# A change to a kernel

A Trainium2 kernel in raw Bass for eight cores. Each change is traced through the code before it is run; then its result is given, and at the end why.

## The inputs

From the reference program:

~~~python
D_MODEL = 1024
BATCH = 8
SEQ = 2048
DEPTH = 2
GRID_W = 64
CTX_LEN = 256
RET_HEADS = 4
RET_DIM = 64
RET_W = RET_HEADS * RET_DIM
RET_CHUNK = 128
MLA_HEADS = 8
MLA_NOPE = 64
MLA_ROPE = 32
MLA_V = 64
MLA_Q_RANK = 256
MLA_KV_RANK = 128
MLA_W = MLA_HEADS * MLA_V
POOL_GROUPS = 4
POOL_WINDOWS = (2, 4, 8, 16)
POOL_W = D_MODEL - RET_W - MLA_W
POOL_GDIM = POOL_W // POOL_GROUPS
MIX_W = RET_W + MLA_W + POOL_W
IN_SIZES = (RET_W, RET_W, RET_W, RET_W, MLA_Q_RANK, MLA_KV_RANK, MLA_ROPE, POOL_W)
IN_W = sum(IN_SIZES)
D_FF = 4 * D_MODEL
Q_BLOCK = 128
ROPE_BASE = 10000.0
EPS = 1e-6
def setup_inputs(seed: int = 0) -> dict:
    key = jax.random.key(seed)
    ks = jax.random.split(key, 20)
    f32 = jnp.float32
    def nrm(k, shape, fan_in):
        return jax.random.normal(k, shape, f32) * (fan_in ** -0.5)
    def gain(k, shape):
        return 1.0 + 0.02 * jax.random.normal(k, shape, f32)
    base = 1.0 - 2.0 ** (-5.0 - jnp.arange(RET_HEADS, dtype=f32))
    logit = jnp.log(base) - jnp.log1p(-base)
    ret_decay_logit = jnp.broadcast_to(logit, (DEPTH, 2, RET_HEADS)) + 0.1 * jax.random.normal(ks[12], (DEPTH, 2, RET_HEADS), f32)
    return {
        "x": jax.random.normal(ks[0], (BATCH, SEQ, D_MODEL), f32),
        "c": jax.random.normal(ks[1], (BATCH, D_MODEL), f32),
        "ctx": jax.random.normal(ks[2], (BATCH, CTX_LEN, D_MODEL), f32),
        "c_ctx": jax.random.normal(ks[3], (D_MODEL,), f32),
        "w_ada": nrm(ks[4], (DEPTH, D_MODEL, 6 * D_MODEL), D_MODEL),
        "b_ada": 0.01 * jax.random.normal(ks[5], (DEPTH, 6 * D_MODEL), f32),
        "norm_mix": gain(ks[6], (DEPTH, D_MODEL)),
        "w_in": nrm(ks[7], (DEPTH, D_MODEL, IN_W), D_MODEL),
        "q_norm": gain(ks[8], (DEPTH, MLA_Q_RANK)),
        "w_uq": nrm(ks[9], (DEPTH, MLA_Q_RANK, MLA_HEADS * (MLA_NOPE + MLA_ROPE)), MLA_Q_RANK),
        "kv_norm": gain(ks[10], (DEPTH, MLA_KV_RANK)),
        "w_ukv": nrm(ks[11], (DEPTH, MLA_KV_RANK, MLA_HEADS * (MLA_NOPE + MLA_V)), MLA_KV_RANK),
        "ret_decay_logit": ret_decay_logit,
        "w_pool": nrm(ks[13], (DEPTH, POOL_GROUPS, POOL_GDIM, POOL_GDIM), POOL_GDIM),
        "pool_scale": 1.0 + 0.1 * jax.random.normal(ks[14], (DEPTH, POOL_W), f32),
        "w_out": nrm(ks[15], (DEPTH, MIX_W, D_MODEL), MIX_W),
        "norm_mlp": gain(ks[16], (DEPTH, D_MODEL)),
        "w_ff1": nrm(ks[17], (DEPTH, D_MODEL, D_FF), D_MODEL),
        "w_ff2": nrm(ks[18], (DEPTH, D_FF, D_MODEL), D_FF),
        "norm_final": gain(ks[19], (D_MODEL,)),
    }
~~~

## The kernel

This version passes the check below. Parts that the changes do not touch are left out, as marked.

~~~python
import numpy as np
from contextlib import ExitStack
import concourse.bass as bass
import concourse.mybir as mybir
from concourse.bass_utils import run_bass_kernel_spmd
F32 = mybir.dt.float32
BF16 = mybir.dt.bfloat16
ALU = mybir.AluOpType
AF = mybir.ActivationFunctionType
AX = mybir.AxisListType
D = 1024
T = 2304
NT = 18
BLK = [(0, 256), (256, 512), (768, 512), (1280, 512), (1792, 512)]
EPS = 1e-6
SCALE_MLA = 96.0 ** -0.5
B_ORDER = [1, 0] + list(range(17, 1, -1))
class Sig:
# ... lines 19 to 21 left out
    def at(self, *key):
        return (self.sem, 0) if Sig.counting else (self.sem, self.n[key])
    def tick(self, *key):
        if Sig.counting:
            assert key not in self.n, key
            self.total += self.step
            self.n[key] = self.total
        else:
            self.told += self.step
            assert self.n[key] == self.told, (key, self.n[key], self.told)
        return self.sem, self.step
class Counting:
    def wait_ge(self, *a, **k):
        return self
    then_inc = matmul = transpose = activation = tensor_tensor = tensor_scalar = tensor_copy = wait_ge
    scalar_tensor_tensor = reduce_sum = reciprocal = memset = affine_select = dma_start = drain = wait_ge
class Arena:
    def __init__(self, nc, base, limit):
        self.nc, self.off, self.limit, self.n = nc, base, limit, 0
    def alloc(self, name, shape, dt, off=None):
        sz = 2 if dt == BF16 else 4
        for s in shape[1:]:
            sz *= s
        sz = (sz + 63) // 64 * 64
        if off is None:
            off = self.off
            self.off += sz
        assert off + sz <= self.limit, "SBUF overflow: %s needs %d at %d" % (name, sz, off)
        self.n += 1
        return self.nc.alloc_sbuf_tensor_at("%s_%d" % (name, self.n), list(shape), dt, offset=off)
# ... lines 52 to 55 left out
def qblocks(l):
    return [0, 1, 2, 3, 4] if l == 0 else [1, 2, 3, 4]
# ... lines 58 to 61 left out
def att_steps(l):
# ... lines 63 to 69 left out
    for qi, bi in enumerate(order):
        jobs = [(bi, h, p) for h in range(8) for p in range(npair(bi))]
# ... lines 72 to 87 left out
def build_nc():
# ... lines 89 to 93 left out
    w_ada_d = din("w_ada", [2, D, 6144])
# ... lines 95 to 120 left out
    def bank(b, p0, p1, c0, c1):
        if b < 4:
            o = 512 * (b % 2)
            return ps2[b // 2][p0:p1, o + c0:o + c1]
        if b < 7:
            return ps1[b - 4][p0:p1, c0:c1]
        return psT32[p0:p1, c0:c1]
    ar = Arena(nc, 16512, 229344)
    X = ar.alloc("X", [128, 8, T], F32)
    H_OFF = ar.off
    H = ar.alloc("H", [128, 8, T], BF16)
    ident = ar.alloc("ident", [128, 128], BF16)
    ones = ar.alloc("ones", [128, 128], BF16)
# ... lines 134 to 140 left out
    A12 = [ar.alloc("A1", [128, 2, 8, 2], F32), ar.alloc("A2", [128, 2, 8, 2], F32)]
    AF_ = ar.alloc("AFin", [128, 8], F32)
# ... lines 143 to 146 left out
    lg = ar.alloc("lg", [128, 2, 2, 4], F32)
    lg2 = ar.alloc("lg2", [128, 2, 2, 2], F32)
    ones2 = ar.alloc("ones2", [128, 128], BF16)
    ecol = ar.alloc("ecol", [128, 2], F32)
    small = ar.alloc("small", [128, 64], F32)
    epsb = ar.alloc("epsb", [128, 4], F32)
    base = ar.off
# ... lines 154 to 160 stand in the diff
    Wg = ar.alloc("Wg", [128, 8, 256], BF16)
    Wout_r = ar.alloc("Wout_r", [128, 2, 1024], BF16)
    rope = [ar.alloc("rope", [128, 2, 512], F32) for _ in range(2)]
    kr = ar.alloc("kr", [128, 2, T], BF16)
    vbt = ar.alloc("vbt", [128, NT, 256], BF16)
    Wvf = ar.alloc("Wvf", [128, 8, 256], F32, off=ar.off)
    Sbf = ar.alloc("Sbf", [128, NT, 2, 2, 64], BF16)
    t1f = [ar.alloc("t1f", [128, 512], F32) for _ in range(2)]
    t2f = [ar.alloc("t2f", [128, 512], F32) for _ in range(2)]
# ... lines 170 to 174 left out
    Sf = [ar.alloc("Sf", [128, 2, 64], F32) for _ in range(4)]
    r1 = ar.off
# ... lines 177 to 180 left out
    vw = [ar.alloc("vw", [128, 512], BF16) for _ in range(4)]
# ... lines 182 to 184 left out
    ar.off = r1
    qr = [ar.alloc("qr", [128, 2, 512], BF16) for _ in range(2)]
    qd = [ar.alloc("qd", [128, 2, 512], BF16) for _ in range(2)]
    sqr = ar.alloc("sqr", [128, 2, 512], BF16)
    mixr = [ar.alloc("mixr", [128, 2, 512], BF16) for _ in range(2)]
    SD = [ar.alloc("SD", [128, 2, 2, 2, 128], BF16) for _ in range(2)]
# ... lines 191 to 193 left out
    ar.off = base
# ... lines 195 to 199 left out
    pooledT = [ar.alloc("pooledT", [64, 4, 128], BF16) for _ in range(2)]
    mixp = [ar.alloc("mixp", [64, 4, 512], BF16) for _ in range(2)]
    QRING = 10
    ar.off = base
    cqn = ar.alloc("cqn", [128, 2, T], BF16)
    ckvn = ar.alloc("ckvn", [128, T], BF16)
    rden = ar.alloc("rden", [128, 512], F32, off=ar.off)
    kpe96 = ar.alloc("kpe96", [128, T], BF16)
    rq = [ar.alloc("rq", [128, 2, 512], F32) for _ in range(2)]
# ... lines 209 to 211 left out
    qpe = ar.alloc("qpe", [128, 2, 512], BF16, off=ar.off)
    Wukv = ar.alloc("Wukv", [128, 1024], BF16)
    Wout_m = ar.alloc("Wout_m", [128, 4, 1024], BF16)
    m1 = ar.off
    Wm1 = ar.alloc("Wm1", [128, 8, 416], BF16)
    Wm2 = ar.alloc("Wm2", [128, 8, 96], BF16)
    sqc = [ar.alloc("sqc", [128, 3, 512], BF16) for _ in range(2)]
    rsc = [ar.alloc("rsc", [128, 2, 512], F32) for _ in range(2)]
    ar.off = m1
    kTm = ar.alloc("kTm", [128, 8, T], BF16, off=H_OFF)
    vaug = ar.alloc("vaug", [128, NT, 4, 192], BF16)
    qTh = [ar.alloc("qTh", [128, 512], BF16) for _ in range(QRING)]
    PT = [ar.alloc("PT", [128, 1024], BF16) for _ in range(3)]
    mixm = [ar.alloc("mixm", [128, 4, 512], BF16) for _ in range(2)]
    ar.off = base
    W1 = [ar.alloc("W1", [128, 8, 512], BF16) for _ in range(3)]
# ... lines 228 to 234 stand in the diff
    x_in = [sig("x_in%d" % c, 16) for c in range(8)]
    const_in = sig("const_in", 16)
    wada_in = [sig("wada_in%d" % i, 16) for i in range(2)]
    wk_in, wq_in, wg_in, woutr_in = sig("wk_in", 16), sig("wq_in", 16), sig("wg_in", 16), sig("woutr_in", 16)
    wvf_in, rtab_in, rope_in = sig("wvf_in", 16), sig("rtab_in", 16), [sig("rope_in%d" % i, 16) for i in range(2)]
    wu_in, wpl_in, woutp_in, bands_in = sig("wu_in", 16), sig("wpl_in", 16), sig("woutp_in", 16), sig("bands_in", 16)
    wm1_in, wm2_in = sig("wm1_in", 16), sig("wm2_in", 16)
    ang_in = [sig("angles_in%d" % i, 16) for i in range(2)]
    wuq_in, wukv_in, woutm_in = sig("wuq_in", 16), sig("wukv_in", 16), sig("woutm_in", 16)
    w1_in = [sig("w1_in%d" % i, 16) for i in range(3)]
    w2_in = [sig("w2_in%d" % i, 16) for i in range(3)]
    out_done = [sig("out_done%d" % i, 16) for i in range(4)]
    consts_set = sig("consts_set")
    small_act, small_dve = sig("small_act"), sig("small_dve")
    ada_mm, mod_set, a_set = sig("ada_mm"), sig("mod_set"), sig("a_set")
    sq_done, ss_done, ln_done, rs_done = sig("sq_done"), sig("ss_done"), sig("ln_done"), sig("rs_done")
    tf_done, h_done = sig("tf_done"), sig("h_done")
# ... lines 252 to 260 left out
    ff1_done, relu_done, h1_done, ff2_done, x2_done = (sig("ff1_done"), sig("relu_done"), sig("h1_done"),
                                                       sig("ff2_done"), sig("x2_done"))
    ost_done = sig("ost_done")
    stage_end = {e: sig("stage_" + e) for e in ("pe", "act", "dve", "pool", "sp")}
    ADA = [(0, j) for j in range(6)] + [(1, j) for j in range(6)]
    adai = {k: i for i, k in enumerate(ADA)}
    NORMS = [(0, 0, range(5)), (0, 1, range(5)), (1, 0, range(5)), (1, 1, range(1, 5)), (2, 0, range(1, 5))]
    norm_blocks = {(l, p): list(b) for l, p, b in NORMS}
    def stage_over(e, name, l, stage):
        e.drain().then_inc(*stage_end[name].tick(l, stage))
        for other in stage_end:
            if other != name:
                e.wait_ge(*stage_end[other].at(l, stage))
    def mod(l, vi, c, w):
        return modT[:, l, vi * 8 + c, w:w + 1]
    def xblk(c, bi):
        t0, n = BLK[bi]
        return X[:, c, t0:t0 + n]
    def xupdate(dve, l, gvi, oc, bi, b):
        n = BLK[bi][1]
        return dve.scalar_tensor_tensor(out=xblk(oc, bi), in0=bank(b, 0, 128, 0, n), scalar=mod(l, gvi, oc, int(bi == 0)),
                                        in1=xblk(oc, bi), op0=ALU.mult, op1=ALU.add)
    def sp_setup(sp):
        for c in range(8):
            sp.dma_start(out=X[:, c, :], in_=xT_d[c * 128:(c + 1) * 128, :]).then_inc(*x_in[c].tick())
        sp.dma_start(out=cc[:, :, :], in_=cc_d.rearrange("p (k w) -> p k w", w=2)).then_inc(*const_in.tick(0))
        sp.dma_start(out=bT[:, :, :], in_=b_ada_d.rearrange("p (l m) -> p l m", l=2)).then_inc(*const_in.tick(1))
        sp.dma_start(out=gmix[:, :, :], in_=gmix_d.rearrange("p (l c) -> p l c", l=2)).then_inc(*const_in.tick(2))
        sp.dma_start(out=gmlp[:, :, :], in_=gmlp_d.rearrange("p (l c) -> p l c", l=2)).then_inc(*const_in.tick(3))
        sp.dma_start(out=gfin[:, :], in_=gfin_d).then_inc(*const_in.tick(4))
        sp.dma_start(out=qn[:, :, :], in_=qn_d.rearrange("p (l c) -> p l c", l=2)).then_inc(*const_in.tick(5))
        sp.dma_start(out=kvn[:, :], in_=kvn_d).then_inc(*const_in.tick(6))
        sp.dma_start(out=psc[:, :, :], in_=psc_d.rearrange("p (l g) -> p l g", l=2)).then_inc(*const_in.tick(7))
        sp.dma_start(out=lgt[:, :], in_=logit_d).then_inc(*const_in.tick(8))
        sp.dma_start(out=ecol[:, :], in_=ecol_d).then_inc(*const_in.tick(9))
        sp.dma_start(out=small[:, 32:34], in_=ecol_d).then_inc(*const_in.tick(10))
    def pool_setup(pool):
# ... lines 298 to 301 left out
        pool.memset(ones[:, :], 1.0).then_inc(*consts_set.tick(2))
        pool.memset(epsb[:, 0:1], 1024.0 * EPS).then_inc(*consts_set.tick(3))
        pool.memset(epsb[:, 1:2], EPS).then_inc(*consts_set.tick(4))
        pool.memset(epsb[:, 2:3], 1.0).then_inc(*consts_set.tick(5))
        pool.memset(epsb[:, 3:4], 0.0).then_inc(*consts_set.tick(6))
    def act_setup(act):
        act.wait_ge(*const_in.at(10))
        act.wait_ge(*consts_set.at(6))
        act.activation(out=small[:, 0:16], in_=cc[:, :, :].rearrange("p k w -> p (k w)"), func=AF.Exp,
                       scale=-1.0).then_inc(*small_act.tick("c"))
        act.activation(out=small[:, 16:32], in_=lgt[:, :], func=AF.Exp, scale=-1.0).then_inc(*small_act.tick("lg0"))
        act.wait_ge(*small_act.at("lg0"))
        act.activation(out=small[:, 16:32], in_=small[:, 16:32], func=AF.Ln,
                       bias=epsb[:, 2:3]).then_inc(*small_act.tick("lg1"))
        act.wait_ge(*small_dve.at("lg"))
    def dve_setup(dve):
        dve.memset(ones2[:, :], 0.0).then_inc(*small_dve.tick("z2"))
        dve.wait_ge(*small_dve.at("z2"))
# ... lines 320 to 323 left out
        dve.tensor_scalar(out=small[:, 0:16], in0=small[:, 0:16], scalar1=1.0, scalar2=None,
                          op0=ALU.add).then_inc(*small_dve.tick("c1"))
        dve.wait_ge(*small_dve.at("c1"))
        dve.reciprocal(out=small[:, 0:16], in_=small[:, 0:16]).then_inc(*small_dve.tick("c2"))
        dve.wait_ge(*small_dve.at("c2"))
        dve.tensor_tensor(out=silc[:, :, :].rearrange("p k w -> p (k w)"), in0=cc[:, :, :].rearrange("p k w -> p (k w)"),
                          in1=small[:, 0:16], op=ALU.mult).then_inc(*small_dve.tick("silc"))
        dve.wait_ge(*small_act.at("lg1"))
        dve.tensor_scalar(out=lg[:, :, :, :].rearrange("p l d h -> p (l d h)"), in0=small[:, 16:32], scalar1=-1.0,
                          scalar2=None, op0=ALU.mult).then_inc(*small_dve.tick("lg0"))
        dve.wait_ge(*small_dve.at("lg0"))
        by_pair = lg[:, :, :, :].rearrange("p l d (a b) -> p l d a b", b=2)
        dve.tensor_copy(out=lg2[0:64, :, :, :], in_=by_pair[0:64, :, :, :, 0])
        dve.tensor_copy(out=lg2[64:128, :, :, :], in_=by_pair[64:128, :, :, :, 1]).then_inc(*small_dve.tick("lg"))
        dve.tensor_scalar(out=AF_[:, :], in0=gfin[:, :], scalar1=32.0, scalar2=None,
# ... lines 339 to 345 stand in the diff
            pool.wait_ge(*ada_mm.at(*ADA[i - 2]))
        pool.dma_start(out=wada_slot(l, j)[:, :, :],
                       in_=w_ada_d[l].rearrange("(k p) n -> p k n", p=128)[:, :, j * 1024:(j + 1) * 1024]
                       ).then_inc(*wada_in[i % 2].tick(l, j))
    def pe_ada(pe, l, j):
        i = adai[l, j]
        pe.wait_ge(*wada_in[i % 2].at(l, j))
        if i == 0:
            pe.wait_ge(*small_dve.at("silc"))
        else:
            pe.wait_ge(*mod_set.at(*ADA[i - 1]))
        slot = wada_slot(l, j)
        for m in range(8):
            for k in range(8):
                ins = pe.matmul(bank(6, 0, 128, m * 2, m * 2 + 2), slot[:, k, m * 128:(m + 1) * 128], silc[:, k, :],
                                start=k == 0, stop=k == 7)
        ins.then_inc(*ada_mm.tick(l, j))
    def dve_ada(dve, l, j):
        dve.wait_ge(*ada_mm.at(l, j))
        dve.tensor_tensor(out=modT[:, l, j * 8:(j + 1) * 8, :],
                          in0=bank(6, 0, 128, 0, 16).rearrange("p (m w) -> p m w", w=2),
                          in1=bc(bT[:, l, j * 8:(j + 1) * 8], 2, [128, 8, 2]), op=ALU.add).then_inc(*mod_set.tick(l, j))
    def dve_ada_scale(dve, l, which):
        A, g, vi = A12[which], (gmix, gmlp)[which], (1, 4)[which]
        dve.wait_ge(*mod_set.at(l, vi))
        dve.tensor_scalar(out=A[:, l, :, :], in0=modT[:, l, vi * 8:(vi + 1) * 8, :], scalar1=1.0, scalar2=32.0,
                          op0=ALU.add, op1=ALU.mult).then_inc(*a_set.tick(l, which, 0))
        dve.wait_ge(*a_set.at(l, which, 0))
        dve.tensor_tensor(out=A[:, l, :, :], in0=A[:, l, :, :], in1=bc(g[:, l, :], 2, [128, 8, 2]),
                          op=ALU.mult).then_inc(*a_set.tick(l, which, 1))
    def pe_norm(pe, l, p):
        bs = norm_blocks[l, p]
        for i, bi in enumerate(bs):
            n = BLK[bi][1]
            pe.wait_ge(*sq_done.at(l, p, bi))
            if i >= 2:
                pe.wait_ge(*ln_done.at(l, p, bs[i - 2]))
            for c in range(8):
                ins = pe.matmul(bank(i % 2, 0, 128, 0, n), ones[:, :], n_sq[i % 2][:, c, 0:n], start=c == 0, stop=c == 7)
            ins.then_inc(*ss_done.tick(l, p, bi))
    def act_norm(act, l, p):
        bs = norm_blocks[l, p]
        if l == 0 and p == 0:
            for c in range(8):
                act.wait_ge(*x_in[c].at())
        for i, bi in enumerate(bs):
            t0, n = BLK[bi]
            if i >= 2:
                act.wait_ge(*ss_done.at(l, p, bs[i - 2]))
            act.activation(out=n_sq[i % 2][:, :, 0:n], in_=X[:, :, t0:t0 + n],
# ... lines 396 to 410 stand in the diff
                act.wait_ge(*tf_done.at(l, p, bi, c))
                act.activation(out=H[:, c, t0:t0 + n], in_=n_tf[c % 2][:, 0:n], func=AF.Identity,
                               bias=mod(l, 3 * p, c, int(bi == 0))).then_inc(*h_done.tick(l, p, bi, c))
    def dve_norm(dve, l, p):
        bs = norm_blocks[l, p]
        dve.wait_ge(*a_set.at(l, p, 1))
        if l == 0 and p == 0:
            for c in range(8):
                dve.wait_ge(*x_in[c].at())
        for i, bi in enumerate(bs):
            n = BLK[bi][1]
            dve.wait_ge(*rs_done.at(l, p, bi))
            for c in range(8):
                if i > 0 or c >= 2:
                    dve.wait_ge(*(h_done.at(l, p, bi, c - 2) if c >= 2 else h_done.at(l, p, bs[i - 1], c + 6)))
                dve.scalar_tensor_tensor(out=n_tf[c % 2][:, 0:n], in0=xblk(c, bi),
                                         scalar=A12[p][:, l, c, int(bi == 0):int(bi == 0) + 1], in1=n_rs[i % 2][:, 0:n],
                                         op0=ALU.mult, op1=ALU.mult).then_inc(*tf_done.tick(l, p, bi, c))
# ... lines 429 to 432 left out
    def slot_b(tb):
        i = B_ORDER.index(tb)
# ... lines 435 to 449 left out
    def sp_ret(sp, l):
        wv = w_in_d[l].rearrange("(k p) n -> p k n", p=128)
        sp.dma_start(out=Wvf[:, :, :], in_=wv[:, :, 512:768]).then_inc(*wvf_in.tick(l))
        sp.dma_start(out=mconst[:, :, :], in_=mconst_d.rearrange("p (a i) -> p a i", a=4)).then_inc(*rtab_in.tick(l, 0))
        sp.dma_start(out=efree[:, :, :], in_=efree_d.rearrange("p (a i) -> p a i", a=2)).then_inc(*rtab_in.tick(l, 1))
        rv = ropeR_d.rearrange("p (a t) -> p a t", a=2)
        for i, (what, bi) in enumerate(RT_USES):
            if i == 2 or i == 3:
                sp.wait_ge(*k_dve.at(l, "t", i - 1, 1))
            elif i == 4:
                sp.wait_ge(*o_dve.at(l, "t", 4, 1))
            elif i == 5:
# ... lines 462 to 464 left out
    def rope_tab(l, what, bi):
        i = RT_USES.index((what, bi)) if (what, bi) in RT_USES else RT_USES.index(("k", bi))
        return rope[RT_BUF[i]], rope_in[RT_BUF[i]].at(l, *RT_USES[i])
    def act_ret_tables(act, l):
        for d_ in range(2):
            ins = act.activation(out=wk2[:, :, d_], in_=lg[:, l, d_, :], func=AF.Exp, scale=ecol[:, d_:d_ + 1])
        ins.then_inc(*rt_act.tick(l, "wk"))
        act.activation(out=G2[:, :, :], in_=lg2[:, l, :, :], func=AF.Exp, scale=128.0).then_inc(*rt_act.tick(l, "G"))
        act.wait_ge(*rtab_in.at(l, 1))
        for h in range(4):
            if h > 0:
                act.wait_ge(*rt_dve.at(l, "M", h - 1))
            act.activation(out=mtmp[:, 0, :], in_=mconst[:, 0, :], func=AF.Exp,
                           scale=lg[:, l, 0, h:h + 1]).then_inc(*rt_act.tick(l, "m0", h))
            act.activation(out=mtmp[:, 1, :], in_=mconst[:, 1, :], func=AF.Exp,
                           scale=lg[:, l, 1, h:h + 1]).then_inc(*rt_act.tick(l, "m1", h))
# ... lines 481 to 484 left out
    def dve_ret_tables(dve, l):
        dve.wait_ge(*rt_act.at(l, "wk"))
        dve.tensor_scalar(out=wk2[:, :, :], in0=wk2[:, :, :], scalar1=0.125, scalar2=None,
                          op0=ALU.mult).then_inc(*rt_dve.tick(l, "wk"))
        dve.wait_ge(*wvf_in.at(l))
        w4 = Wvf[:, :, :].rearrange("p k (h e) -> p (k h) e", h=4)
        dve.reduce_sum(out=vmean[:, :], in_=w4, axis=AX.X).then_inc(*rt_dve.tick(l, "vm"))
        dve.wait_ge(*rt_dve.at(l, "vm"))
        dve.tensor_scalar(out=vmean[:, :], in0=vmean[:, :], scalar1=-1.0 / 64.0, scalar2=None,
                          op0=ALU.mult).then_inc(*rt_dve.tick(l, "vm2"))
# ... lines 495 to 498 left out
        for h in range(4):
            dve.wait_ge(*rt_act.at(l, "m0", h))
            dve.tensor_tensor(out=mtmp[:, 0, :], in0=mtmp[:, 0, :], in1=mconst[:, 2, :],
                              op=ALU.mult).then_inc(*rt_dve.tick(l, "m0", h))
            dve.wait_ge(*rt_act.at(l, "m1", h))
            dve.tensor_tensor(out=mtmp[:, 1, :], in0=mtmp[:, 1, :], in1=mconst[:, 3, :],
                              op=ALU.mult).then_inc(*rt_dve.tick(l, "m1", h))
# ... lines 506 to 508 left out
    def pe_states(pe, l):
        def proj(bi):
            t0, n = BLK[bi]
# ... lines 512 to 529 left out
        for bi in range(5):
# ... lines 531 to 559 left out
        for bi in range(5):
# ... lines 561 to 574 left out
        for bi in (0, 4, 3, 2, 1):
# ... lines 576 to 579 left out
    def dve_rope(dve, sg, l, what, bi, p, ba, out, key):
# ... lines 581 to 583 left out
        else:
# ... lines 585 to 588 left out
            dve.tensor_tensor(out=t2f[p][:, :], in0=bank(ba + 1, 0, 128, 0, n), in1=tab[:, 1, :],
                              op=ALU.mult).then_inc(*sg.tick(l, "t", bi, p))
            dve.wait_ge(*sg.at(l, "t", bi, p))
            ins = dve.tensor_tensor(out=out, in0=t1f[p][:, :], in1=t2f[p][:, :], op=ALU.add)
            if p == 1:
                ins.then_inc(*sg.tick(l, key, bi))
    def dve_states(dve, l):
        def keys(bi):
            t0, n = BLK[bi]
# ... lines 598 to 600 left out
        def values(bi):
            for tb in tiles_of(bi):
# ... lines 603 to 607 left out
                dve.tensor_tensor(out=vw[tb % 4][:, :].rearrange("p (h d e) -> p h d e", h=4, d=2),
                                  in0=bc(pv, 2, [128, 4, 2, 64]), in1=bc(wk2[:, :, :], 3, [128, 4, 2, 64]),
                                  op=ALU.mult).then_inc(*k_dve.tick(l, "vw", tb))
        keys(0)
        values(0)
        for bi in range(5):
# ... lines 614 to 643 left out
    def pe_outs(pe, l):
# ... lines 645 to 653 left out
        def queries(i):
            bi = order[i]
            t0, n = BLK[bi]
# ... lines 657 to 688 left out
        for i, bi in enumerate(order):
            t0, n = BLK[bi]
# ... lines 691 to 742 left out
    def act_outs(act, l):
        order = outs(l)
        def gate(i):
# ... lines 746 to 750 left out
            act.activation(out=both(l2, n), in_=pair(0, n), func=AF.Ln, bias=epsb[:, 1:2],
                           scale=1.0 / 64.0).then_inc(*o_act.tick(l, "l2", bi))
            act.wait_ge(*o_dve.at(l, "cm", bi))
            act.activation(out=both(l2, n), in_=both(l2, n), func=AF.Exp, scale=-1.0).then_inc(*o_act.tick(l, "r", bi))
        for i, bi in enumerate(order):
# ... lines 756 to 813 left out
        for i, bi in enumerate(order):
# ... lines 815 to 848 left out
    def ends(tb):
        t0, n = BLK[blk_of(tb)]
# ... lines 851 to 943 left out
    ANGLES = [("p", bi) for bi in range(1, 5)] + [("q", bi) for bi in range(1, 5)]
    def sp_angles(sp, l, what, bi):
        i = ANGLES.index((what, bi))
        if i >= 2:
            was, b0 = ANGLES[i - 2]
            sp.wait_ge(*(mp_dve.at(l, b0, "r2") if was == "p" else at_dve.at(l, "r1", b0, 1)))
        sp.dma_start(out=rq[i % 2][:, :, :], in_=ropeM_d.rearrange("p (a t) -> p a t", a=2)[:, :, (bi - 1) * 512:bi * 512]
                     ).then_inc(*ang_in[i % 2].tick(l, what, bi))
# ... lines 952 to 955 left out
        for bi in range(1, 5):
            sp_angles(sp, l, "p", bi)
    def pe_mproj(pe, l):
        pe.wait_ge(*wm1_in.at(l))
        pe.wait_ge(*wm2_in.at(l))
        for bi in range(5):
            t0, n = BLK[bi]
# ... lines 963 to 993 left out
    def act_mproj(act, l):
        for bi in range(5):
# ... lines 996 to 1004 left out
            for m in ([0] if need_q else []) + [1]:
# ... lines 1006 to 1008 left out
                act.activation(out=rsc[i2][:, m, 0:n], in_=bank(3 + m, 0, 128, 0, n), func=AF.Ln, bias=epsb[:, 1:2],
                               scale=(1.0 / 256.0, 1.0 / 128.0)[m]).then_inc(*mp_act.tick(l, bi, "ln", m))
                act.wait_ge(*mp_act.at(l, bi, "ln", m))
                act.activation(out=rsc[i2][:, m, 0:n], in_=rsc[i2][:, m, 0:n], func=AF.Exp,
                               scale=-0.5).then_inc(*mp_act.tick(l, bi, "rs", m))
    def dve_mproj(dve, l):
        for bi in range(5):
            t0, n = BLK[bi]
# ... lines 1017 to 1024 left out
            dve.scalar_tensor_tensor(out=ckvn[:, t0:t0 + n], in0=bank(2, 0, 128, 0, n), scalar=kvn[:, l:l + 1],
                                     in1=rsc[i2][:, 1, 0:n], op0=ALU.mult,
                                     op1=ALU.mult).then_inc(*mp_dve.tick(l, bi, "c", 2))
            dve.wait_ge(*mp_pe.at(l, bi, "kp"))
            if bi == 0:
                dve.tensor_copy(out=kpe96[64:96, t0:t0 + n], in_=bank(5, 64, 96, 0, n)).then_inc(*mp_dve.tick(l, bi, "kpe"))
# ... lines 1031 to 1035 left out
            dve.tensor_tensor(out=rt1[64:96, 0:n], in0=bank(5, 64, 96, 0, n), in1=tab[64:96, 0, 0:n],
                              op=ALU.mult).then_inc(*mp_dve.tick(l, bi, "r1"))
            dve.wait_ge(*mp_pe.at(l, bi, "ks"))
            dve.tensor_tensor(out=rt2[64:96, 0:n], in0=bank(6, 64, 96, 0, n), in1=tab[64:96, 1, 0:n],
                              op=ALU.mult).then_inc(*mp_dve.tick(l, bi, "r2"))
# ... lines 1041 to 1052 left out
    def q_freed(l, bi, h):
# ... lines 1054 to 1056 left out
        old = qorder(l)[i // 8]
# ... lines 1058 to 1063 left out
        for bi in qorder(l):
# ... lines 1065 to 1084 left out
    def pe_kv(pe, l):
        pe.wait_ge(*wukv_in.at(l))
        for i, (what, j, bi) in enumerate(KV):
            if i >= 8:
                pe.wait_ge(*kv_out(l, i - 8))
            if what == "k":
                t0, n = BLK[bi]
# ... lines 1092 to 1098 left out
    def act_kv(act, l):
        for i, (what, j, bi) in enumerate(KV):
# ... lines 1101 to 1103 left out
            if what == "k":
                t0, n = BLK[bi]
# ... lines 1106 to 1111 left out
    def dve_kv(dve, l):
        for i, (what, j, bi) in enumerate(KV):
# ... lines 1114 to 1116 left out
            if what == "k":
                t0, n = BLK[bi]
# ... lines 1119 to 1133 left out
    def pe_att(pe, l):
# ... lines 1135 to 1141 left out
        jobs, heads = [], []
        for st in att_steps(l):
            if st[0] == "qa":
                bi, a = st[1:]
                t0, n = BLK[bi]
# ... lines 1147 to 1155 left out
            elif st[0] == "qn":
                bi, j = st[1:]
                t0, n = BLK[bi]
# ... lines 1159 to 1165 left out
            elif st[0] == "s":
# ... lines 1167 to 1171 left out
                if len(jobs) >= 2:
                    pe.wait_ge(*p_done.at(l, *jobs[-2]))
# ... lines 1174 to 1205 left out
    def act_att(act, l):
        act_kv(act, l)
        jobs = []
        for st in att_steps(l):
            if st[0] == "s":
# ... lines 1211 to 1214 left out
                if c >= 3:
                    act.wait_ge(*pv_done.at(l, *jobs[c - 3]))
                jobs.append((bi, h, p))
                act.activation(out=PT[c % 3][:, :].rearrange("p (a i) -> p a i", a=2)[:, :, 0:n],
                               in_=ps2[c % 2][:, :].rearrange("p (a i) -> p a i", a=2)[:, :, 0:n], func=AF.Exp,
                               scale=SCALE_MLA).then_inc(*p_done.tick(l, bi, h, p))
    def dve_att(dve, l):
# ... lines 1222 to 1226 left out
        for st in att_steps(l):
            if st[0] == "qa":
                bi, a = st[1:]
                n = BLK[bi][1]
                if order.index(bi):
                    for h in range(4 * a, 4 * a + 4):
                        dve.wait_ge(*qpe_in[h].at(l, order[order.index(bi) - 1]))
                if not bi:
                    b, _ = side.take("qpe", bi, a)
                    dve.wait_ge(*side_pe.at(l, "qa", bi, a, 0))
                    dve.tensor_copy(out=qpe[:, a, 0:n], in_=bank(b, 0, 128, 0, n)).then_inc(*at_dve.tick(l, "qpe", bi, a))
                    continue
                tab, there = angles(l, "q", bi)
                dve.wait_ge(*there)
                if a or order.index(bi):
                    dve.wait_ge(*(at_dve.at(l, "qpe", bi, 0) if a else at_dve.at(l, "qpe", order[order.index(bi) - 1], 1)))
                for s, t in ((0, rt1), (1, rt2)):
                    b, _ = side.take("r%d" % s, bi, a)
                    dve.wait_ge(*side_pe.at(l, "qa", bi, a, s))
                    dve.tensor_tensor(out=t[:, 0:n], in0=bank(b, 0, 128, 0, n), in1=tab[:, s, 0:n],
                                      op=ALU.mult).then_inc(*at_dve.tick(l, "r%d" % s, bi, a))
# ... lines 1248 to 1250 left out
            elif st[0] == "qn":
                bi, j = st[1:]
                n = BLK[bi][1]
                b, _ = side.take("qn", bi, j)
# ... lines 1255 to 1260 left out
            elif st[0] == "fin":
                bi, h = st[1:]
                n = BLK[bi][1]
                qi = order.index(bi)
# ... lines 1265 to 1269 left out
                if qi >= 2 and h == 0:
                    dve.wait_ge(*side_pe.at(l, "w", order[qi - 2], 7))
                dve.tensor_tensor(out=mixm[qi % 2][o0:o0 + 64, h // 2, 0:n], in0=bank(4 + h % 2, o0, o0 + 64, 0, n),
                                  in1=rden[o0:o0 + 64, 0:n], op=ALU.mult).then_inc(*at_dve.tick(l, "mix", bi, h))
            elif st[0] == "w":
                bi, oc = st[1:]
# ... lines 1276 to 1286 stand in the diff
                           in_=w_ff1_d[l].rearrange("(k p) n -> p k n", p=128)[:, :, g * 512:(g + 1) * 512]
                           ).then_inc(*w1_in[s].tick(l, g))
            pool.dma_start(out=W2[s][:, :, :],
                           in_=w_ff2_d[l, g * 512:(g + 1) * 512, :].rearrange("(k p) n -> p k n", p=128)
# ... lines 1291 to 1387 stand in the diff
            t0, n = BLK[bi]
# ... lines 1389 to 1395 stand in the diff
        pe.wait_ge(*consts_set.at(6))
        for l in range(2):
# ... lines 1398 to 1408 stand in the diff
            pe_pool(pe, l)
            stage_over(pe, "pe", l, "pool")
            pe_mproj(pe, l)
# ... lines 1412 to 1427 stand in the diff
            stage_over(act, "act", l, "ret")
            act_pool(act, l)
            stage_over(act, "act", l, "pool")
            act_mproj(act, l)
# ... lines 1432 to 1442 stand in the diff
            if l == 0:
# ... lines 1444 to 1455 stand in the diff
            stage_over(dve, "dve", l, "ret")
            dve_pool(dve, l)
            stage_over(dve, "dve", l, "pool")
            dve_mproj(dve, l)
# ... lines 1460 to 1477 stand in the diff
            stage_over(pool, "pool", l, "pool")
            pool_mproj(pool, l)
            pool_att(pool, l)
# ... lines 1481 to 1493 stand in the diff
            sp_mproj(sp, l)
# ... lines 1495 to 1503 stand in the diff
    with stack:
        block = stack.enter_context(nc.Block())
        block.tensor(pe_program)
        block.scalar(act_program)
        block.vector(dve_program)
        block.gpsimd(pool_program)
        block.sync(sp_program)
    return nc
def _consts():
# ... lines 1513 to 1528 left out
    for wi, w in enumerate((2, 4, 8, 16)):
# ... lines 1530 to 1603 left out
~~~

## The check

Each version is built for the chip and then run in the instruction-level simulator with its race detector on. The run must end, and the outputs must be finite and agree with the reference within bounds. A version can fail by a data race, a semaphore race, a deadlock, NaN or inf, wrong values, a read of memory that it has not written, or a refusal by the build. The simulator fills memory that was never written with NaN and refuses most reads of bytes that still belong to an earlier tile.

## Change 1, to the kernel above

~~~diff
--- before.py
+++ after.py
@@ -154,7 +154,6 @@
     n_sq = [ar.alloc("sq", [128, 8, 512], BF16) for _ in range(2)]
     n_rs = [ar.alloc("rs", [128, 512], F32) for _ in range(2)]
     n_tf = [ar.alloc("tmpf", [128, 512], F32) for _ in range(2)]
-    n_ost = [ar.alloc("ost", [128, 512], F32) for _ in range(4)]
     wada0 = [ar.alloc("wada", [128, 8, 1024], BF16) for _ in range(2)]
     ar.off = base
     WqA = ar.alloc("WqA", [128, 8, 512], BF16)
@@ -228,7 +227,11 @@
     W2 = [ar.alloc("W2", [128, 4, 1024], BF16) for _ in range(3)]
     rl = [ar.alloc("rl", [128, 512], F32) for _ in range(2)]
     h1 = [ar.alloc("h1", [128, 4, 512], BF16) for _ in range(2)]
-    wada1 = [ar.alloc("wada", [128, 8, 1024], BF16) for _ in range(2)]
+    m_sq = ar.alloc("sq", [128, 8, 512], BF16)
+    m_rs = [ar.alloc("rs", [128, 512], F32) for _ in range(2)]
+    m_tf = [ar.alloc("tmpf", [128, 512], F32) for _ in range(2)]
+    wada1 = ar.alloc("wada", [128, 8, 1024], BF16, off=ar.off)
+    ost = [ar.alloc("ost", [128, 512], F32) for _ in range(4)]
     stack = ExitStack()
     def sig(name, step=1):
         return Sig(stack.enter_context(nc.semaphore(name)), step)
@@ -339,7 +342,7 @@
                           op0=ALU.mult).then_inc(*small_dve.tick("afin"))
         dve.wait_ge(*consts_set.at(6))
     def wada_slot(l, j):
-        return (wada0 if l == 0 else wada1)[adai[l, j] % 2]
+        return wada0[j % 2] if l == 0 else wada1
     def pool_ada(pool, l, j):
         i = adai[l, j]
         if j >= 2:
@@ -396,15 +399,12 @@
                            func=AF.Square).then_inc(*sq_done.tick(l, p, bi))
             act.wait_ge(*ss_done.at(l, p, bi))
             if i >= 2:
-                done = tf_done.at(l, p, bs[i - 2], 7) if l < 2 else ost_done.at(bs[i - 2], 7)
-                act.wait_ge(*done)
+                act.wait_ge(*tf_done.at(l, p, bs[i - 2], 7))
             act.activation(out=n_rs[i % 2][:, 0:n], in_=bank(i % 2, 0, 128, 0, n), func=AF.Ln,
                            bias=epsb[:, 0:1]).then_inc(*ln_done.tick(l, p, bi))
             act.wait_ge(*ln_done.at(l, p, bi))
             act.activation(out=n_rs[i % 2][:, 0:n], in_=n_rs[i % 2][:, 0:n], func=AF.Exp,
                            scale=-0.5).then_inc(*rs_done.tick(l, p, bi))
-            if l == 2:
-                continue
             if i == 0:
                 act.wait_ge(*mod_set.at(l, 3 * p))
             for c in range(8):
@@ -1276,11 +1276,28 @@
                 b, _ = side.take("x", bi, oc)
                 dve.wait_ge(*side_pe.at(l, "w", bi, oc))
                 xupdate(dve, l, 2, oc, bi, b).then_inc(*at_dve.tick(l, "x", bi, oc))
+    def mlp_jobs(l):
+        return [(g, bi) for g in range(8) for bi in qblocks(l)]
+    def norm_seq():
+        return ([(0, 1, bi) for bi in range(5)] + [(1, 0, bi) for bi in range(5)] + [(1, 1, bi) for bi in range(1, 5)]
+                + [(2, 0, bi) for bi in range(1, 5)])
+    def norm_prev(key, back=1):
+        i = norm_seq().index(key)
+        return norm_seq()[i - back] if i >= back else None
+    def ahead(l, k):
+        return (l, 1, qblocks(l)[k]) if k < len(qblocks(l)) else None
+    def behind(l, k):
+        jobs = mlp_jobs(l)
+        return (l + 1, 0, jobs[k][1]) if 0 <= k < len(jobs) and jobs[k][0] == 7 else None
     def pool_mlp(pool, l):
         for g in range(8):
             s = g % 3
-            if l == 0 and 1 <= g <= 6:
-                pool_ada(pool, 1, g - 1)
+            if l == 0 and g < 6:
+                if g:
+                    pool.wait_ge(*ada_mm.at(1, g - 1))
+                pool.dma_start(out=wada1[:, :, :],
+                               in_=w_ada_d[1].rearrange("(k p) n -> p k n", p=128)[:, :, g * 1024:(g + 1) * 1024]
+                               ).then_inc(*wada_in[g % 2].tick(1, g))
             if g >= 3:
                 pool.wait_ge(*ff2_done.at(l, g - 3, 4, 7))
             pool.dma_start(out=W1[s][:, :, :],
@@ -1291,97 +1308,168 @@
                            ).then_inc(*w2_in[s].tick(l, g))
     def mlp_uses(l):
         out = []
-        for g in range(8):
-            for bi in qblocks(l):
-                out += [relu_done.at(l, g, bi, f) for f in range(4)]
-                out += [x2_done.at(l, g, bi, oc) for oc in range(8)]
+        jobs = mlp_jobs(l)
+        for k in range(len(jobs) + 1):
+            if k < len(jobs):
+                out += [relu_done.at(l, *jobs[k], f) for f in range(4)]
+            if k:
+                out += [x2_done.at(l, *jobs[k - 1], oc) for oc in range(8)]
         return out
+    def bank_of(l, k, second, i):
+        return (12 * k + 4 + i if second else 4 * k + 8 * max(k - 1, 0) + i) % 6
+    def pe_norm_block(pe, key):
+        n = BLK[key[2]][1]
+        pe.wait_ge(*sq_done.at(*key))
+        if norm_prev(key):
+            pe.wait_ge(*ln_done.at(*norm_prev(key)))
+        for c in range(8):
+            ins = pe.matmul(bank(7, 0, 128, 0, n), ones[:, :], m_sq[:, c, 0:n], start=c == 0, stop=c == 7)
+        ins.then_inc(*ss_done.tick(*key))
+    def act_norm_squares(act, key):
+        l, p, bi = key
+        t0, n = BLK[bi]
+        if norm_prev(key):
+            act.wait_ge(*ss_done.at(*norm_prev(key)))
+        if p == 0:
+            act.wait_ge(*x2_done.at(l - 1, 7, bi, 7))
+        act.activation(out=m_sq[:, :, 0:n], in_=X[:, :, t0:t0 + n], func=AF.Square).then_inc(*sq_done.tick(*key))
+    def act_norm_root(act, key):
+        l, p, bi = key
+        n = BLK[bi][1]
+        rs = m_rs[norm_seq().index(key) % 2]
+        act.wait_ge(*ss_done.at(*key))
+        old = norm_prev(key, 2)
+        if old:
+            act.wait_ge(*(tf_done.at(*old, 7) if old[0] < 2 else ost_done.at(old[2], 7)))
+        act.activation(out=rs[:, 0:n], in_=bank(7, 0, 128, 0, n), func=AF.Ln, bias=epsb[:, 0:1]).then_inc(*ln_done.tick(*key))
+        act.wait_ge(*ln_done.at(*key))
+        act.activation(out=rs[:, 0:n], in_=rs[:, 0:n], func=AF.Exp, scale=-0.5).then_inc(*rs_done.tick(*key))
+    def act_norm_shift(act, key):
+        l, p, bi = key
+        t0, n = BLK[bi]
+        if l == 2:
+            return
+        for c in range(8):
+            act.wait_ge(*tf_done.at(*key, c))
+            act.activation(out=H[:, c, t0:t0 + n], in_=m_tf[c % 2][:, 0:n], func=AF.Identity,
+                           bias=mod(l, 3 * p, c, int(bi == 0))).then_inc(*h_done.tick(*key, c))
+    def dve_norm_block(dve, key):
+        l, p, bi = key
+        n = BLK[bi][1]
+        rs = m_rs[norm_seq().index(key) % 2]
+        dve.wait_ge(*rs_done.at(*key))
+        old = norm_prev(key)
+        for c in range(8):
+            if l == 2:
+                was = (bi, c - 4) if c >= 4 else (old[2], c + 4) if old[0] == 2 else None
+                if was:
+                    dve.wait_ge(*out_done[c % 4].at(*was))
+                dve.scalar_tensor_tensor(out=ost[c % 4][:, 0:n], in0=xblk(c, bi), scalar=AF_[:, c:c + 1], in1=rs[:, 0:n],
+                                         op0=ALU.mult, op1=ALU.mult).then_inc(*ost_done.tick(bi, c))
+                continue
+            if c >= 2:
+                dve.wait_ge(*h_done.at(*key, c - 2))
+            elif old:
+                dve.wait_ge(*h_done.at(*old, c + 6))
+            dve.scalar_tensor_tensor(out=m_tf[c % 2][:, 0:n], in0=xblk(c, bi),
+                                     scalar=A12[p][:, l, c, int(bi == 0):int(bi == 0) + 1], in1=rs[:, 0:n],
+                                     op0=ALU.mult, op1=ALU.mult).then_inc(*tf_done.tick(*key, c))
     def pe_mlp(pe, l):
+        jobs = mlp_jobs(l)
         uses = mlp_uses(l)
-        u = it = 0
-        for g in range(8):
-            s = g % 3
-            if l == 0 and 1 <= g <= 6:
-                pe_ada(pe, 1, g - 1)
-            pe.wait_ge(*w1_in[s].at(l, g))
-            for bi in qblocks(l):
+        u = 0
+        pe_norm_block(pe, ahead(l, 0))
+        for k in range(len(jobs) + 2):
+            if k < len(jobs):
+                g, bi = jobs[k]
                 t0, n = BLK[bi]
-                hb = h1[it % 2]
-                it += 1
+                if bi == qblocks(l)[0]:
+                    if l == 0 and 1 <= g <= 6:
+                        pe_ada(pe, 1, g - 1)
+                    pe.wait_ge(*w1_in[g % 3].at(l, g))
+                if g == 0:
+                    pe.wait_ge(*h_done.at(l, 1, bi, 7))
                 for f in range(4):
                     if u >= 6:
                         pe.wait_ge(*uses[u - 6])
-                    for k in range(8):
-                        ins = pe.matmul(bank(u % 6, 0, 128, 0, n), W1[s][:, k, f * 128:(f + 1) * 128], H[:, k, t0:t0 + n],
-                                        start=k == 0, stop=k == 7)
+                    for c in range(8):
+                        ins = pe.matmul(bank(u % 6, 0, 128, 0, n), W1[g % 3][:, c, f * 128:(f + 1) * 128], H[:, c, t0:t0 + n],
+                                        start=c == 0, stop=c == 7)
                     ins.then_inc(*ff1_done.tick(l, g, bi, f))
                     u += 1
+            if ahead(l, k + 1):
+                pe_norm_block(pe, ahead(l, k + 1))
+            if behind(l, k - 2):
+                pe_norm_block(pe, behind(l, k - 2))
+            if 1 <= k <= len(jobs):
+                g, bi = jobs[k - 1]
+                n = BLK[bi][1]
+                pe.wait_ge(*h1_done.at(l, g, bi, 3))
                 if bi == qblocks(l)[0]:
-                    pe.wait_ge(*w2_in[s].at(l, g))
+                    pe.wait_ge(*w2_in[g % 3].at(l, g))
                 for oc in range(8):
-                    if u >= 6:
-                        pe.wait_ge(*uses[u - 6])
+                    pe.wait_ge(*uses[u - 6])
                     for f in range(4):
-                        if oc == 0:
-                            pe.wait_ge(*h1_done.at(l, g, bi, f))
-                        ins = pe.matmul(bank(u % 6, 0, 128, 0, n), W2[s][:, f, oc * 128:(oc + 1) * 128], hb[:, f, 0:n],
-                                        start=f == 0, stop=f == 3)
+                        ins = pe.matmul(bank(u % 6, 0, 128, 0, n), W2[g % 3][:, f, oc * 128:(oc + 1) * 128],
+                                        h1[(k - 1) % 2][:, f, 0:n], start=f == 0, stop=f == 3)
                     ins.then_inc(*ff2_done.tick(l, g, bi, oc))
                     u += 1
     def act_mlp(act, l):
-        u = 0
-        prev = []
-        for g in range(8):
-            for bi in qblocks(l):
+        jobs = mlp_jobs(l)
+        act_norm_squares(act, ahead(l, 0))
+        act_norm_root(act, ahead(l, 0))
+        act_norm_shift(act, ahead(l, 0))
+        for k in range(len(jobs) + 2):
+            if ahead(l, k + 1):
+                act_norm_squares(act, ahead(l, k + 1))
+            if k < len(jobs):
+                g, bi = jobs[k]
                 n = BLK[bi][1]
                 for f in range(4):
                     act.wait_ge(*ff1_done.at(l, g, bi, f))
-                    if len(prev) >= 2:
-                        act.wait_ge(*h1_done.at(*prev[-2]))
-                    prev.append((l, g, bi, f))
-                    act.activation(out=rl[f % 2][:, 0:n], in_=bank(u % 6, 0, 128, 0, n),
+                    was = (*jobs[k], f - 2) if f >= 2 else (*jobs[k - 1], f + 2) if k else None
+                    if was:
+                        act.wait_ge(*h1_done.at(l, *was))
+                    act.activation(out=rl[f % 2][:, 0:n], in_=bank(bank_of(l, k, 0, f), 0, 128, 0, n),
                                    func=AF.Relu).then_inc(*relu_done.tick(l, g, bi, f))
-                    u += 1
-                u += 8
+            if ahead(l, k + 1):
+                act_norm_root(act, ahead(l, k + 1))
+                act_norm_shift(act, ahead(l, k + 1))
+            if behind(l, k - 2):
+                act_norm_root(act, behind(l, k - 2))
+                act_norm_shift(act, behind(l, k - 2))
+            if behind(l, k - 1):
+                act_norm_squares(act, behind(l, k - 1))
     def dve_mlp(dve, l):
-        u = it = 0
-        done = []
-        for g in range(8):
-            if l == 0 and 1 <= g <= 6:
-                dve_ada(dve, 1, g - 1)
-                if g == 6:
-                    dve_ada_scale(dve, 1, 0)
-                    dve_ada_scale(dve, 1, 1)
-            for bi in qblocks(l):
+        jobs = mlp_jobs(l)
+        dve_norm_block(dve, ahead(l, 0))
+        for k in range(len(jobs) + 2):
+            if k < len(jobs):
+                g, bi = jobs[k]
                 n = BLK[bi][1]
-                hb = h1[it % 2]
-                it += 1
-                if len(done) >= 2:
-                    dve.wait_ge(*ff2_done.at(l, *done[-2], 7))
-                done.append((g, bi))
+                if l == 0 and 1 <= g <= 6 and bi == qblocks(l)[0]:
+                    dve_ada(dve, 1, g - 1)
+                    if g == 6:
+                        dve_ada_scale(dve, 1, 0)
+                        dve_ada_scale(dve, 1, 1)
+                if k >= 2:
+                    dve.wait_ge(*ff2_done.at(l, *jobs[k - 2], 7))
                 for f in range(4):
                     dve.wait_ge(*relu_done.at(l, g, bi, f))
-                    dve.tensor_tensor(out=hb[:, f, 0:n], in0=rl[f % 2][:, 0:n], in1=rl[f % 2][:, 0:n],
+                    dve.tensor_tensor(out=h1[k % 2][:, f, 0:n], in0=rl[f % 2][:, 0:n], in1=rl[f % 2][:, 0:n],
                                       op=ALU.mult).then_inc(*h1_done.tick(l, g, bi, f))
-                    u += 1
+            if ahead(l, k + 1):
+                dve_norm_block(dve, ahead(l, k + 1))
+            if behind(l, k - 2):
+                dve_norm_block(dve, behind(l, k - 2))
+            if 1 <= k <= len(jobs):
+                g, bi = jobs[k - 1]
                 for oc in range(8):
                     dve.wait_ge(*ff2_done.at(l, g, bi, oc))
                     if g:
                         dve.wait_ge(*x2_done.at(l, g - 1, bi, oc))
-                    xupdate(dve, l, 5, oc, bi, u % 6).then_inc(*x2_done.tick(l, g, bi, oc))
-                    u += 1
-    def dve_final(dve):
-        bs = norm_blocks[2, 0]
-        dve.wait_ge(*small_dve.at("afin"))
-        for i, bi in enumerate(bs):
-            n = BLK[bi][1]
-            dve.wait_ge(*rs_done.at(2, 0, bi))
-            for c in range(8):
-                if i > 0 or c >= 4:
-                    dve.wait_ge(*(out_done[c % 4].at(bi, c - 4) if c >= 4 else out_done[c % 4].at(bs[i - 1], c + 4)))
-                dve.scalar_tensor_tensor(out=n_ost[c % 4][:, 0:n], in0=xblk(c, bi), scalar=AF_[:, c:c + 1],
-                                         in1=n_rs[i % 2][:, 0:n], op0=ALU.mult,
-                                         op1=ALU.mult).then_inc(*ost_done.tick(bi, c))
+                    xupdate(dve, l, 5, oc, bi, bank_of(l, k, 1, oc) if k < len(jobs) else bank_of(l, k, 1, oc - 4)
+                            ).then_inc(*x2_done.tick(l, g, bi, oc))
     def sp_final(sp):
         bs = norm_blocks[2, 0]
         for bi in bs:
@@ -1389,7 +1477,7 @@
             for c in range(8):
                 sp.wait_ge(*ost_done.at(bi, c))
                 sp.dma_start(out=outT_d[c * 128:(c + 1) * 128, t0 - 256:t0 - 256 + n],
-                             in_=n_ost[c % 4][:, 0:n]).then_inc(*out_done[c % 4].tick(bi, c))
+                             in_=ost[c % 4][:, 0:n]).then_inc(*out_done[c % 4].tick(bi, c))
         for i in range(4):
             sp.wait_ge(*out_done[i].at(bs[-1], 4 + i))
     def pe_program(pe):
@@ -1398,11 +1486,10 @@
             if l == 0:
                 pe_ada(pe, 0, 0)
                 pe_ada(pe, 0, 1)
-            pe_norm(pe, l, 0)
-            if l == 0:
+                pe_norm(pe, l, 0)
                 for j in range(2, 6):
                     pe_ada(pe, 0, j)
-            stage_over(pe, "pe", l, "norm1")
+                stage_over(pe, "pe", l, "norm1")
             pe_states(pe, l)
             pe_outs(pe, l)
             stage_over(pe, "pe", l, "ret")
@@ -1412,16 +1499,14 @@
             stage_over(pe, "pe", l, "proj")
             pe_att(pe, l)
             stage_over(pe, "pe", l, "att")
-            pe_norm(pe, l, 1)
-            stage_over(pe, "pe", l, "norm2")
             pe_mlp(pe, l)
             stage_over(pe, "pe", l, "mlp")
-        pe_norm(pe, 2, 0)
     def act_program(act):
         act_setup(act)
         for l in range(2):
-            act_norm(act, l, 0)
-            stage_over(act, "act", l, "norm1")
+            if l == 0:
+                act_norm(act, l, 0)
+                stage_over(act, "act", l, "norm1")
             act_ret_tables(act, l)
             act_states(act, l)
             act_outs(act, l)
@@ -1432,11 +1517,8 @@
             stage_over(act, "act", l, "proj")
             act_att(act, l)
             stage_over(act, "act", l, "att")
-            act_norm(act, l, 1)
-            stage_over(act, "act", l, "norm2")
             act_mlp(act, l)
             stage_over(act, "act", l, "mlp")
-        act_norm(act, 2, 0)
     def dve_program(dve):
         dve_setup(dve)
         for l in range(2):
@@ -1444,12 +1526,11 @@
                 dve_ada(dve, 0, 0)
                 dve_ada(dve, 0, 1)
                 dve_ada_scale(dve, 0, 0)
-            dve_norm(dve, l, 0)
-            if l == 0:
+                dve_norm(dve, l, 0)
                 for j in range(2, 6):
                     dve_ada(dve, 0, j)
                 dve_ada_scale(dve, 0, 1)
-            stage_over(dve, "dve", l, "norm1")
+                stage_over(dve, "dve", l, "norm1")
             dve_ret_tables(dve, l)
             dve_states(dve, l)
             dve_outs(dve, l)
@@ -1460,18 +1541,15 @@
             stage_over(dve, "dve", l, "proj")
             dve_att(dve, l)
             stage_over(dve, "dve", l, "att")
-            dve_norm(dve, l, 1)
-            stage_over(dve, "dve", l, "norm2")
             dve_mlp(dve, l)
             stage_over(dve, "dve", l, "mlp")
-        dve_final(dve)
     def pool_program(pool):
         pool_setup(pool)
         for l in range(2):
             if l == 0:
                 for j in range(6):
                     pool_ada(pool, 0, j)
-            stage_over(pool, "pool", l, "norm1")
+                stage_over(pool, "pool", l, "norm1")
             pool_ret(pool, l)
             stage_over(pool, "pool", l, "ret")
             pool_pool(pool, l)
@@ -1481,13 +1559,13 @@
             stage_over(pool, "pool", l, "proj")
             pool_ones(pool, l)
             stage_over(pool, "pool", l, "att")
-            stage_over(pool, "pool", l, "norm2")
             pool_mlp(pool, l)
             stage_over(pool, "pool", l, "mlp")
     def sp_program(sp):
         sp_setup(sp)
         for l in range(2):
-            stage_over(sp, "sp", l, "norm1")
+            if l == 0:
+                stage_over(sp, "sp", l, "norm1")
             sp_ret(sp, l)
             stage_over(sp, "sp", l, "ret")
             stage_over(sp, "sp", l, "pool")
@@ -1495,9 +1573,9 @@
             stage_over(sp, "sp", l, "proj")
             sp_att(sp, l)
             stage_over(sp, "sp", l, "att")
-            stage_over(sp, "sp", l, "norm2")
+            if l == 1:
+                sp_final(sp)
             stage_over(sp, "sp", l, "mlp")
-        sp_final(sp)
     for walk in (pe_program, act_program, dve_program, pool_program, sp_program):
         walk(Counting())
     Sig.counting = False
~~~

### Trace

1. The diff in order, without judgement.
 - Norm-stage buffers: `n_ost` goes.
 - MLP region: `wada1` becomes one slot at `off=ar.off`; `m_sq`, `m_rs`, `m_tf` are new, and `ost` is allocated over `wada1`.
 - `wada_slot`: picks by layer.
 - `act_norm`: loses its l == 2 branches.
 - `mlp_jobs`, `norm_seq`, `ahead`, `behind`: new orderings.
 - `pool_mlp`: one-slot w_ada loads on `wada_in[g % 2]`.
 - `mlp_uses`, `bank_of`: new order of PSUM banks 0 to 5.
 - `pe_norm_block`, `act_norm_*`, `dve_norm_block`: norms inside the MLP, on bank 7.
 - `pe_mlp`, `act_mlp`, `dve_mlp`: ff2 of a job runs one iteration after its ff1.
 - `dve_final`: removed, and `sp_final` reads `ost`.
 - Programs: the norm2 stage goes, norm1 stays only for l == 0, and `sp_final` moves before the last barrier.

2. Space. Out: two wada slots, 2 x 16384 = 32768 bytes. In: m_sq 8192, m_rs 4096, m_tf 4096, wada1 16384 = 32768 bytes. The `ost` tiles take 8192 bytes inside the wada1 extent, and `off=` does not advance the arena. The region ends no higher than before.

3. Could `ost` overwrite live w_ada data? `wada1` is loaded only when `l == 0`; `ost` is written only for key l == 2, inside layer 1's MLP. The `stage_over` barriers lie between. Closed.

4. w_ada loads. For g = 0 there is no wait; for g = 1 to 5 the pool queue waits `ada_mm.at(1, g - 1)`, which PE posts at the start of group g, after reading the slot. `adai[1, g]` = 6 + g has the parity of g, so the semaphore index agrees. PE needs load g - 1, issued an iteration earlier. There is no cycle.

5. Removed waits. `dve_norm` waited on `a_set`; `dve_norm_block` does not. The Trainium skill's VectorE page says a same-engine read-after-write needs a semaphore, so is A12 safe? For (0, 1) and (1, 1) the `stage_over` drains cover it. For (1, 0), `dve_ada_scale(dve, 1, 1)` waits `a_set.at(1, 1, 0)`, a later count on the same semaphore, so the earlier multiply has completed. `mod(1, 0)` is covered by the wait on `mod_set.at(1, 1)` before any `tf_done` of layer 1. `AF_` lies behind several drains. All close.

6. Norm buffers. `m_sq` is rewritten after `ss_done` of the previous key; bank 7 after `ln_done` of it; `m_rs` after `tf_done` two keys back, or `ost_done` where that key has l == 2; `m_tf` after `h_done` two uses back. For X, squares of (1, 0, bi) wait `x2_done.at(0, 7, bi, 7)`. In the ahead direction, DVE waits `rs_done` of block j, which follows its squares, before updating X of block j. The definition of `psT32` is left out, so the width of bank 7 is not settled here.

7. Cycles across iterations. At iteration k ACT does relu of k, then the root and shift, then squares of behind(k - 1), which wait on DVE's updates of iteration k. Those need PE's ff2 of iteration k, which follows a norm matmul whose squares ACT issued at the end of k - 1. Every wait points to earlier work or to the same iteration in consistent order. No deadlock appears.

8. The bank order on PE. `u` counts units: 4 for ff1 of job k, then 8 for ff2 of job k - 1.
 - k = 0: ff1 takes u = 0 to 3, banks 0 to 3; no ff2.
 - k = 1: ff1 takes u = 4 to 7, banks 4, 5, 0, 1; ff2 of job 0 takes u = 8 to 15, banks 2, 3, 4, 5, 0, 1, 2, 3.
 - General k >= 1: ff1 starts at 12k - 8, ff2 at 12k - 4.
 `mlp_uses` appends in the same order, so `uses[u - 6]` is the reader expected for the same bank.

9. ACT's side: `4 * k + 8 * max(k - 1, 0) + i` gives 0 for k = 0, 4 for k = 1, 16 for k = 2; PE has 0, 4, 16. These agree.

10. DVE's side: does `12 * k + 4 + i` agree with 12k - 4 + oc? For k = 1, oc = 0 it gives 16 % 6 = 4, while PE wrote unit 8, bank 2. A middle trip, k = 10: PE has 116 % 6 = 2, DVE has 124 % 6 = 4. Last trip, k = 40 in layer 0: PE starts ff2 at 12·40 - 8 = 472, bank 4; DVE calls `bank_of(l, k, 1, oc - 4)`, 12·40 + 0 = 480, bank 0. The difference is 8 units, two banks modulo 6, on every trip. No printed line adjusts it: `bank_of(l, k, 1, oc) if k < len(jobs)` feeds `xupdate` directly.

11. What DVE meets first. In iteration 1 it waits `ff2_done.at(0, 0, 0, 0)`, set by unit 8, and reads bank 4. Bank 4 last held ff1 of job 1, f = 0, from unit 4. PE next writes bank 4 at unit 10, ff2 oc = 2, and waits only `uses[4]`, which is `relu_done(0, 0, 1, 0)`. That relu was already finished, because DVE's h1 loop waited for it before this point. DVE has not waited for unit 10, and unit 10 does not wait for DVE.

12. Does another line order that pair? `x2_done` of oc = 0 is first awaited at unit 14 (`uses[8]`), after unit 10. The `ff2_done` count DVE holds covers only unit 8. So DVE's read of bank 4 and PE's write to bank 4 are unordered on every schedule, on the same partitions and columns 0 to 255. The PSUM page of the Trainium skill says that such access to one bank and quadrant by two engines is a collision and that the hardware does not arbitrate.

13. Weighing. The wrong banks would also put wrong sums into X, but those values would be compared only at the end. The unordered pair arises in the first update of layer 0's MLP, so the race detector should report it first. The operands are otherwise legal, and neither deadlock nor overflow was found. The forecast is a data race on a PSUM bank between PE's ff2 write and DVE's `xupdate` read.

Verdict before the run: it fails with a data race (chance of passing: 3 in 100).

### Result

The version failed with a data race.

~~~text
PsumBankConflict: PSUM bank conflict (core 0): DVE READ(ps1_0) and the earlier PE WRITE(ps1_0) both use PSUM bank 4, partitions 0-31, and nothing orders them: the earlier instruction is PE instruction #3755 and engine DVE is only synchronized with PE instructions through #3747.
Prior Instruction I-5186 :  PE Matmult out=[dt.float32@ps1_0_set:[[512, 128], [1, 256]]] in=[dt.bfloat16@h1_130_172_set+1536:[[2048, 128], [1, 256]], dt.bfloat16@W2_125_167_set+3328:[[4096, 128], [1, 128]]] start_tensor_calc=False stop_tensor_calc=True tile_size=(128, 128) tile_position=(0, 0)  update:S[ff2_done]++1
Current Instruction I-20568 : DVE TensorScalarPtr out=[dt.float32@X_1_43_set:[[18432, 128], [1, 256]]] in=[dt.float32@ps1_0_set:[[512, 128], [1, 256]], dt.float32@modT_8_50_set+81:[[192, 128], [1, 1]], dt.float32@X_1_43_set:[[18432, 128], [1, 256]]] op0=AluOpType.mult reverse0=False op1=AluOpType.add reverse1=False apply_transpose=False is_tensor_scalar_addr=False is_scalar_tensor_tensor=True is_tensor_tensor_scan=False negate_second_output=False  update:S[x2_done]++1
~~~

## Trying a fix

Steps 10 and 11: PE #3755 is the last ff2 matmul for `oc` 2, in bank 4. DVE, synchronized through #3747, `oc` 0, reads that bank, not bank 2. `12 * k + 4 + i` in `bank_of` must count from `12 * k - 4`; one sign there mends both `xupdate` cases.

~~~diff
--- before.py
+++ after.py
@@ -1317,5 +1317,5 @@
         return out
     def bank_of(l, k, second, i):
-        return (12 * k + 4 + i if second else 4 * k + 8 * max(k - 1, 0) + i) % 6
+        return (12 * k - 4 + i if second else 4 * k + 8 * max(k - 1, 0) + i) % 6
     def pe_norm_block(pe, key):
         n = BLK[key[2]][1]
~~~

DVE now reads units 8 to 15 at k = 1, as PE wrote them. In the last trip of layer 0, `oc - 4` gives 480 - 4 + oc - 4 = 472 + oc, again PE's unit. Each `uses[u - 6]` then names the real reader of its bank. No count or space changes. The later norms, `ost` and the removed barriers have not yet run past this fault, but their waits chain when walked, so a pass is likely. Chance of passing: 90 in 100.

The patched version passed the check.

The pass confirms that the sign removes the conflict, and that the later norms, `ost` and the dropped barriers hold in the simulator; the patched version was not run on a chip. It cures the fault: DVE now reads the bank that PE wrote, with no wait added and no part of the change given up. The `oc - 4` case of the last trip comes out right through the same line, so no other place needs mending.

## Why change 1 failed

The rule, from the PSUM page of the Trainium skill, is that accesses by two engines to one bank and quadrant must be ordered. `ff2_done` of an `oc` orders DVE after PE's matmuls up to and including that `oc`, and not with PE's later write of another bank, which here waits only for `relu_done`. Before the change DVE stepped its own `u` in PE's order, so wait and bank agreed. On a chip the two accesses collide if they overlap in time, and the read can then return wrong data; the wrong bank spoils the sum in any case (not run).

The trace in hindsight. The forecast was right. One line overreaches: step 8 gives 12k - 4 as the start of ff2 for every `k` >= 1, but the last trip has no ff1 and starts at 12k - 8, as step 10 correctly uses. Step 10 decided it, by comparing PE's running unit with DVE's formula, and steps 11 and 12 named the reported pair; all three hold. The doubt in step 6, the width of bank 7, rested on the left-out `psT32`; the patched version keeps those norm lines and passes, which settles it for the simulator only. The same pass supports the closings on space, A12 and deadlock in steps 2, 5 and 7.

To carry over. When a loop is skewed so that one engine keeps a running bank counter and another computes the bank by formula, evaluate both for the first, a middle and the last trip, and check that the wait before a read covers the write of the bank that is read, and that the next write of that bank waits for the read.
